# A change to a kernel

A Trainium2 kernel in Tile. Each change is traced through the code before it is run; then its result is given, and at the end why.

## The inputs

From the reference program:

~~~python
D_MODEL = 1024
BATCH = 1
SEQ = 512
DEPTH = 1
HEAD_DIM = 64
N_HEADS = D_MODEL // HEAD_DIM
ML_HEADS = N_HEADS // 4
FOX_HEADS = (N_HEADS - ML_HEADS) // 2
MOBA_HEADS = N_HEADS - ML_HEADS - FOX_HEADS
FOX_W = FOX_HEADS * HEAD_DIM
ML_W = ML_HEADS * HEAD_DIM
MOBA_W = MOBA_HEADS * HEAD_DIM
Q_BLOCK = 128
ML_CHUNK = 64
ML_CONV = 4
MOBA_BLOCK = 256
MOBA_TOPK = 3
ALIBI_MAX = 8.0
D_FF = ((8 * D_MODEL // 3 + 255) // 256) * 256
EPS = 1e-6
SPLIT_SIZES = (FOX_W, FOX_W, FOX_W, FOX_HEADS,
               ML_W, ML_W, ML_W, ML_HEADS, ML_HEADS, ML_W,
               MOBA_W, MOBA_W, MOBA_W)
IN_COLS = sum(SPLIT_SIZES)
kernel_name = 'hybrid_fox_mlstm_moba_block'
_drawn_inputs = setup_inputs
def setup_inputs(seed: int = 0) -> dict:
    key = jax.random.key(seed)
    ks = jax.random.split(key, 22)
    n = jax.random.normal
    f32 = jnp.float32
    return {
        'x': n(ks[0], (BATCH, SEQ, D_MODEL), f32),
        'c': n(ks[1], (BATCH, D_MODEL), f32),
        'w_ada': n(ks[2], (DEPTH, D_MODEL, 6 * D_MODEL), f32) * (0.5 * D_MODEL ** -0.5),
        'b_ada': n(ks[3], (DEPTH, 6 * D_MODEL), f32) * 0.01,
        'norm1_g': 1.0 + 0.02 * n(ks[4], (DEPTH, D_MODEL), f32),
        'norm2_g': 1.0 + 0.02 * n(ks[5], (DEPTH, D_MODEL), f32),
        'w_in': n(ks[6], (DEPTH, D_MODEL, IN_COLS), f32) * D_MODEL ** -0.5,
        'fox_f_bias': 2.0 + 0.1 * n(ks[7], (DEPTH, FOX_HEADS), f32),
        'fox_q_g': 1.0 + 0.02 * n(ks[8], (DEPTH, HEAD_DIM), f32),
        'fox_k_g': 1.0 + 0.02 * n(ks[9], (DEPTH, HEAD_DIM), f32),
        'ml_conv_w': n(ks[10], (DEPTH, ML_CONV, 2 * ML_W), f32) * ML_CONV ** -0.5,
        'ml_conv_b': 0.01 * n(ks[11], (DEPTH, 2 * ML_W), f32),
        'ml_i_bias': 0.1 * n(ks[12], (DEPTH, ML_HEADS), f32),
        'ml_f_bias': 3.0 + 0.1 * n(ks[13], (DEPTH, ML_HEADS), f32),
        'ml_h_g': 1.0 + 0.02 * n(ks[14], (DEPTH, ML_W), f32),
        'moba_q_g': 1.0 + 0.02 * n(ks[15], (DEPTH, HEAD_DIM), f32),
        'moba_k_g': 1.0 + 0.02 * n(ks[16], (DEPTH, HEAD_DIM), f32),
        'w_out': n(ks[17], (DEPTH, D_MODEL, D_MODEL), f32) * D_MODEL ** -0.5,
        'w_gate_up': n(ks[18], (DEPTH, D_MODEL, 2 * D_FF), f32) * D_MODEL ** -0.5,
        'w_down': n(ks[19], (DEPTH, D_FF, D_MODEL), f32) * D_FF ** -0.5,
    }
def setup_inputs(seed=0):
    import zlib
    import numpy as np
    out = dict(_drawn_inputs(seed))
    spreads = {}
    factors = {'b_ada': 5.728,
     'norm1_g': 8.0,
     'norm2_g': 8.0,
     'fox_f_bias': 8.0,
     'fox_q_g': 8.0,
     'fox_k_g': 8.0,
     'ml_conv_b': 64.0,
     'ml_i_bias': 64.0,
     'ml_f_bias': 8.0,
     'ml_h_g': 51.671,
     'moba_q_g': 8.0,
     'moba_k_g': 8.0}
    for name, (base, spread) in spreads.items():
        noise = np.random.default_rng([zlib.crc32(name.encode()), seed]).standard_normal(out[name].shape)
        drawn = base * np.exp(spread * noise) if base else spread * noise
        out[name] = __import__('jax').numpy.asarray(drawn.astype(out[name].dtype))
    for name, factor in factors.items():
        out[name] = (out[name] * factor).astype(out[name].dtype)
    return out
~~~

## The kernel

This version passes the check below.

~~~python
from contextlib import ExitStack
import concourse.bass as bass
import concourse.tile as tile
from concourse import mybir
from concourse.masks import make_identity
from concourse._compat import with_exitstack
F32 = mybir.dt.float32
F32R = mybir.dt.float32r
I32 = mybir.dt.int32
AF = mybir.ActivationFunctionType
ALU = mybir.AluOpType
AX = mybir.AxisListType
PSUM = bass.MemoryType.PSUM
P = 128
SEQ = 512
NT = SEQ // P
D = 1024
NK = D // P
DFF = 2816
NJ = DFF // P
EPS = 1e-6
NPRM = 88
NS = 4
WB = 6
WS = 4
SHK = 6
PRE = 4
FIRST = 12.5
RATE = 1.1
POST = 58
PREP = 4
LAG = 2
ADA0 = 6
OKT = (0, 1, 2, 5, 3, 4)
PTB = 2
SB = 4
BIG = 1e30
SQD = 1
WLG = 2
HFD = ()
ORD = "LWXCST"
OW = 0
OX = 0
OC = 2
OT = 3
FQ, FK, FV, FF = 0, 384, 768, 1152
MQK, MV, MO = 1158, 1670, 1934
BQ, BK, BV = 2190, 2574, 2958
@with_exitstack
def hybrid_block_kernel(
    ctx: ExitStack,
    tc: tile.TileContext,
    x, c, w_ada, b_ada, w_in, ml_h_g, w_out, w_gate_up, w_down, prm, gate_b, alibi, out,
    dbg=None,
):
    nc = tc.nc
    V, S, G, TE, SY = nc.vector, nc.scalar, nc.gpsimd, nc.tensor, nc.sync
    dbg = dbg or {}
    def dump(key, src):
        if key in dbg:
            SY.dma_start(dbg[key], src)
    cp = ctx.enter_context(tc.tile_pool(name="cp", bufs=1))
    ps = ctx.enter_context(tc.tile_pool(name="ps", bufs=1, space=PSUM))
    PSB = {"g": 4, "s": 2, "t": 2}
    def bank(tag, name):
        return ps.tile([P, 512], F32, tag=tag, name=name, bufs=PSB[tag])
    def f32(ap):
        return ap.bitcast(F32)
    ident = cp.tile([P, P], F32, name="ident")
    make_identity(nc, ident)
    ones = cp.tile([P, P], F32, name="ones")
    G.memset(ones, 1.0)
    tri = cp.tile([P, P], F32, name="tri")
    G.memset(tri, 1.0)
    G.affine_select(out=tri, in_=tri, pattern=[[1, P]], compare_op=ALU.is_ge,
                    fill=0.0, base=0, channel_multiplier=-1)
    mask = cp.tile([P, 512], F32, name="mask")
    G.memset(mask, 0.0)
    G.affine_select(out=mask[:, 384:512], in_=mask[:, 384:512], pattern=[[-1, P]],
                    compare_op=ALU.is_ge, fill=BIG, base=0, channel_multiplier=1)
    maskT = cp.tile([P, P], F32, name="maskT")
    G.memset(maskT, 0.0)
    G.affine_select(out=maskT, in_=maskT, pattern=[[1, P]], compare_op=ALU.is_ge,
                    fill=BIG, base=0, channel_multiplier=-1)
    cT = cp.tile([P, 8], F32, name="cT")
    SY.dma_start(cT, c[0].rearrange("(p k) -> p k", k=8))
    prmT = cp.tile([P, NPRM], F32, name="prmT")
    SY.dma_start(prmT, prm)
    gbias = cp.tile([P, 14], F32, name="gbias")
    SY.dma_start(gbias, gate_b.partition_broadcast(P))
    cs = cp.tile([P, 8], F32, name="cs")
    S.activation(cs, cT, AF.Silu)
    b1sc = cp.tile([P, 2, 8], F32, name="b1sc")
    V.tensor_scalar(b1sc[:, 0, :], prmT[:, 8:16], 1.0, None, op0=ALU.add)
    V.tensor_scalar(b1sc[:, 1, :], prmT[:, 32:40], 1.0, None, op0=ALU.add)
    gq8 = cp.tile([P, 2], F32, name="gq8")
    V.tensor_scalar(gq8[:, 0:1], prmT[:, 84:85], -0.125, None, op0=ALU.mult)
    V.tensor_scalar(gq8[:, 1:2], prmT[:, 86:87], -0.125, None, op0=ALU.mult)
    w_ada_v = w_ada[0].rearrange("(p k) n -> p k n", k=8)
    tiny = ctx.enter_context(tc.tile_pool(name="tiny", bufs=2))
    def rsqrt_(y, v, tag):
        shp = list(v.shape)
        sh = tiny.tile(shp, I32, tag=tag + "s", name=tag + "s")
        a = tiny.tile(shp, F32, tag=tag + "a", name=tag + "a")
        b = tiny.tile(shp, F32, tag=tag + "b", name=tag + "b")
        V.tensor_scalar(sh, v.bitcast(I32), 1, None, op0=ALU.logical_shift_right)
        V.tensor_scalar(y.bitcast(I32), sh, -1.0, float(0x5F3759DF), op0=ALU.mult, op1=ALU.add)
        for _ in range(3):
            V.scalar_tensor_tensor(a, y, -0.5, v, op0=ALU.mult, op1=ALU.mult)
            V.tensor_tensor(b, a, y, op=ALU.mult)
            V.scalar_tensor_tensor(y, b, 1.5, y, op0=ALU.add, op1=ALU.mult)
    def mm3(o, ah, al, wh, wl, start, stop):
        TE.matmul(o, ah, wh, start=start, stop=False)
        TE.matmul(o, ah, wl, start=False, stop=False)
        TE.matmul(o, al, wh, start=False, stop=stop)
    g1b = cp.tile([P, D], F32, name="g1b")
    mod2 = cp.tile([P, 2, 8], F32, name="mod2")
    actp = ctx.enter_context(tc.tile_pool(name="actp", bufs=1))
    st = ExitStack()
    def act_tile(name, dt=F32R):
        return actp.tile([P, 512], dt, tag="act", name=name, bufs=26)
    def act_pair(name):
        return act_tile(name + "h"), act_tile(name + "l")
    hnT = [act_pair(f"hn{k}") for k in range(NK)]
    yT = [None] * NK
    qkz = [act_tile(f"qkz{m}", F32) for m in range(4)]
    adp = ctx.enter_context(tc.tile_pool(name="adp", bufs=2))
    wp = ctx.enter_context(tc.tile_pool(name="wp", bufs=WB))
    def wload(src, n, name, lo=None):
        s_ = wp.tile([P, 512], F32, tag="ws", name=name + "s", bufs=WS)
        for a, o in (src if isinstance(src, list) else [(src, 0)]):
            if len(a.shape) == 3:
                w_ = a.shape[1] * a.shape[2]
                SY.dma_start(s_[:, o:o + w_].rearrange("p (a b) -> p a b", a=a.shape[1]), a)
            else:
                SY.dma_start(s_[:, o:o + a.shape[-1]], a)
        h_ = wp.tile([P, 512], F32R, tag="wh", name=name + "h")
        S.activation(h_[:, :n], s_[:, :n], AF.Copy)
        l_ = wp.tile([P, 512], F32R, tag="wl", name=name + "l")
        (lo or V).tensor_tensor(l_[:, :n], s_[:, :n], f32(h_[:, :n]), op=ALU.subtract)
        return h_, l_
    with ExitStack() as s0:
        xp = s0.enter_context(tc.tile_pool(name="xp", bufs=1))
        ap_ = s0.enter_context(tc.tile_pool(name="ap", bufs=2))
        xt = []
        ss = cp.tile([P, NT], F32, name="ss")
        v1 = cp.tile([P, NT], F32, name="v1")
        rs = cp.tile([P, NT], F32, name="rs")
        for t in range(NT):
            xx = xp.tile([P, D], F32, name=f"x{t}")
            SY.dma_start(xx, x[0, t * P:(t + 1) * P, :])
            xt.append(xx)
        for th in (slice(0, 2), slice(2, 4)):
            t0, t1 = th.start, th.start + 1
            sq = [ap_.tile([P, D], F32, tag=f"sq{i}", name=f"sq{t0 + i}", bufs=1) for i in range(2)]
            S.activation(sq[0], xt[t0], AF.Square, accum_out=ss[:, t0:t0 + 1])
            if SQD:
                V.tensor_tensor_reduce(out=sq[1], in0=xt[t1], in1=xt[t1], op0=ALU.mult, op1=ALU.add,
                                       scale=1.0, scalar=0.0, accum_out=ss[:, t1:t1 + 1])
            else:
                S.activation(sq[1], xt[t1], AF.Square, accum_out=ss[:, t1:t1 + 1])
            V.tensor_scalar(v1[:, th], ss[:, th], 1.0 / D, EPS, op0=ALU.mult, op1=ALU.add)
            rsqrt_(rs[:, th], v1[:, th], "n4")
            V.tensor_scalar(xt[t0], xt[t0], rs[:, t0:t1], None, op0=ALU.mult)
            S.activation(xt[t1], xt[t1], AF.Copy, scale=rs[:, t1:t1 + 1])
        gT = [bank("g", f"gT{m}") for m in range(4)]
        box = {}
        def st_load(kc):
            asc = ap_.tile([P, 8, P], F32, tag="asc", name=f"asc{kc}", bufs=4)
            SY.dma_start(asc, w_ada_v[:, :, D + kc * P:D + kc * P + P])
            ash = ap_.tile([P, 8, P], F32, tag="ash", name=f"ash{kc}", bufs=4)
            SY.dma_start(ash, w_ada_v[:, :, kc * P:kc * P + P])
            box["a", kc] = asc, ash
        def st_sum(kc):
            asc, ash = box["a", kc]
            a1 = ap_.tile([P, P], F32, tag="a1", name=f"a1{kc}")
            a2 = ap_.tile([P, P], F32, tag="a2", name=f"a2{kc}")
            V.tensor_scalar(a1, asc[:, 0, :], cs[:, 0:1], None, op0=ALU.mult)
            S.activation(a2, ash[:, 0, :], AF.Copy, scale=cs[:, 0:1])
            for k in range(1, 8):
                V.scalar_tensor_tensor(a1, asc[:, k, :], cs[:, k:k + 1], a1, op0=ALU.mult, op1=ALU.add)
                if k < SHK:
                    S.activation(ash[:, k, :], ash[:, k, :], AF.Copy, scale=cs[:, k:k + 1])
                    G.tensor_tensor(a2, a2, ash[:, k, :], op=ALU.add)
            box["s", kc] = a1, a2
        def st_w(kc):
            box["w", kc] = wload(w_in[0, kc * P:(kc + 1) * P, MQK:MQK + 512], 512, f"w0{kc}",
                                 G if kc % 4 < WLG else V)
        def st_px(kc):
            px = bank("s", f"px{kc}")
            for t in range(NT):
                TE.transpose(px[:, t * P:(t + 1) * P], xt[t][:, kc * P:(kc + 1) * P], ident)
            box["px", kc] = px
        def st_mod(kc):
            asc, ash = box["a", kc]
            a1, a2 = box["s", kc]
            pc = bank("t", f"pc{kc}")
            for k in range(SHK, 8):
                TE.matmul(pc[:, 1:2], ash[:, k, :], cs[:, k:k + 1], start=k == SHK, stop=False)
            TE.matmul(pc[:, 1:2], a2, ones[:, 0:1], start=SHK == 8, stop=True)
            TE.matmul(pc[:, 0:1], a1, ones[:, 0:1], start=True, stop=True)
            m1 = ap_.tile([P, 2], F32, tag="m1", name=f"m1{kc}")
            V.scalar_tensor_tensor(m1[:, 0:1], pc[:, 0:1], b1sc[:, 0, kc:kc + 1],
                                   prmT[:, 48 + kc:49 + kc], op0=ALU.add, op1=ALU.mult)
            V.tensor_tensor(m1[:, 1:2], pc[:, 1:2], prmT[:, kc:kc + 1], op=ALU.add)
            px = box["px", kc]
            hf = ap_.tile([P, 512], F32, tag="hf", name=f"hf{kc}", bufs=2)
            if kc % 8 in HFD:
                V.tensor_scalar(hf, px, m1[:, 0:1], m1[:, 1:2], op0=ALU.mult, op1=ALU.add)
            else:
                S.activation(hf, px, AF.Identity, scale=m1[:, 0:1], bias=m1[:, 1:2])
            hh, hl = hnT[kc]
            S.activation(hh, hf, AF.Copy)
            V.tensor_tensor(hl, hf, f32(hh), op=ALU.subtract)
        def st_T(kc):
            hh, hl = hnT[kc]
            wh, wl = box["w", kc]
            for part in ((wh, hh), (wl, hh), (wh, hl)):
                for m in range(4):
                    ms = slice(m * P, (m + 1) * P)
                    TE.matmul(gT[m], part[0][:, ms], part[1], start=kc == 0 and part[0] is wh and part[1] is hh,
                              stop=kc == NK - 1 and part[1] is hl)
        stages = {"L": (st_load, 0), "S": (st_sum, 0), "W": (st_w, OW), "X": (st_px, OX),
                  "C": (st_mod, OC), "T": (st_T, OT)}
        for i in range(NK + 4):
            for ch in ORD:
                f, off = stages[ch]
                if 0 <= i - off < NK:
                    f(i - off)
        for m in range(4):
            w3 = prmT[:, 76 + m:77 + m]
            cb = prmT[:, 80 + m:81 + m]
            gs_ = ap_.tile([P, 512], F32, tag="gs", name=f"gs{m}", bufs=4)
            if m % 2:
                V.tensor_copy(gs_, gT[m])
            else:
                S.activation(gs_, gT[m], AF.Copy)
            cy = ap_.tile([P, 512], F32, tag="cy", name=f"cy{m}", bufs=4)
            S.activation(cy, gs_, AF.Identity, scale=w3, bias=cb)
            for d in (1, 2, 3):
                wt = prmT[:, 64 + 4 * (3 - d) + m:65 + 4 * (3 - d) + m]
                V.scalar_tensor_tensor(cy[:, d:512], gs_[:, 0:512 - d], wt, cy[:, d:512],
                                       op0=ALU.mult, op1=ALU.add)
            S.activation(qkz[m], cy, AF.Silu)
    for m in range(4):
        dump(f"qkz{m}", qkz[m])
    hp = st.enter_context(tc.tile_pool(name="hp", bufs=1, reuse_waits="tile"))
    steps = []
    def add_group(name, kts, srcf, n, lhs, after):
        box = {}
        def load(kt):
            box["w", kt] = wload(srcf(kt), n, f"{name}w{kt}", G if kt % 2 else V)
        def half(kt, hb):
            if kt == kts[0]:
                for t in (2 * hb, 2 * hb + 1):
                    box[t] = bank("g", f"{name}{t}")
            wh, wl = box["w", kt]
            ah, al = lhs(kt)
            for t in (2 * hb, 2 * hb + 1):
                tsl = slice(t * P, (t + 1) * P)
                mm3(box[t][:, :n], ah[:, tsl], al[:, tsl], wh[:, :n], wl[:, :n],
                    kt == kts[0], kt == kts[-1])
            if kt == kts[-1] and hb == 1:
                after([box[t] for t in range(NT)])
        for kt in kts:
            steps.append((lambda kt=kt: load(kt), lambda hb, kt=kt: half(kt, hb)))
    KTS = list(range(NK))
    def hn(kt):
        return hnT[kt]
    Vm = [hp.tile([P, NT, 2, 130], F32R, tag="V", name=f"Vm{i}", bufs=4) for i in range(2)]
    for i in range(2):
        G.memset(f32(Vm[i][:, :, :, 128:130]), 1.0)
    gt = hp.tile([P, NT, 14], F32, name="gt")
    ng = [P, NT, 10]
    Fc = hp.tile(ng, F32, name="Fc")
    ar = hp.tile(ng, F32, name="ar")
    em = hp.tile([P, NT, 4], F32, name="em")
    RW = hp.tile([P, 512], F32R, name="RW")
    G.memset(f32(RW[0:64, :]), 0.0)
    sel = hp.tile([64, 4, P], F32R, name="sel")
    AL = hp.tile([64, 512], F32R, name="AL")
    def row_constants():
        self_ = hp.tile([P, 512], F32, tag="P1", name="self_", bufs=SB)[0:64, :]
        sv = self_.rearrange("p (h e) -> p h e", h=4)
        G.memset(self_, 1.0)
        for r0 in (0, 32):
            for sg_ in (1, -1):
                G.affine_select(out=sv[r0:r0 + 32], in_=sv[r0:r0 + 32], pattern=[[sg_, 4], [0, P]],
                                compare_op=ALU.is_ge, fill=0.0, base=0, channel_multiplier=-sg_)
        V.tensor_copy(sel, sv)
        al = hp.tile([P, 512], F32, tag="P1", name="al", bufs=SB)
        SY.dma_start(al[0:6, :], alibi)
        S.activation(AL[0:6, :], al[0:6, :], AF.Copy)
        V.tensor_tensor(AL[32:38, :], al[0:6, :], f32(AL[0:6, :]), op=ALU.subtract)
    def after_a(pA):
        for t in range(NT):
            V.tensor_tensor(gt[:, t, :], pA[t][:, 256:270], gbias, op=ALU.add)
        for t in range(NT):
            for i in range(2):
                src = pA[t][:, i * P:(i + 1) * P].rearrange("p (h e) -> p h e", h=2)
                S.activation(Vm[i][:, t, :, 0:64], src, AF.Copy)
                V.tensor_tensor(Vm[i][:, t, :, 64:128], src, f32(Vm[i][:, t, :, 0:64]), op=ALU.subtract)
    def gates_1():
        fx = gt[:, :, 4:14]
        lf, u_, z_, z2, pl = (hp.tile(ng, F32, name=n) for n in ("lf", "u_", "z_", "z2", "pl"))
        V.scalar_tensor_tensor(u_, fx, -1.0, fx, op0=ALU.mult, op1=ALU.max)
        S.activation(u_, u_, AF.Exp, scale=-1.0)
        V.tensor_scalar(z_, u_, 2.0, None, op0=ALU.add)
        V.reciprocal(z_, z_)
        V.tensor_tensor(z_, z_, u_, op=ALU.mult)
        V.tensor_tensor(z2, z_, z_, op=ALU.mult)
        V.tensor_scalar(pl, z2, 1.0 / 17.0, None, op0=ALU.mult)
        for kk in range(7, 0, -1):
            V.scalar_tensor_tensor(pl, pl, 1.0 / (2 * kk + 1), z2, op0=ALU.add, op1=ALU.mult)
        V.scalar_tensor_tensor(pl, pl, 1.0, z_, op0=ALU.add, op1=ALU.mult)
        V.tensor_scalar(lf, fx, 0.0, None, op0=ALU.min)
        V.scalar_tensor_tensor(lf, pl, -2.0, lf, op0=ALU.mult, op1=ALU.add)
        pre = hp.tile([P, 2, 10], F32, name="pre")
        V.tensor_tensor(pre[:, 0, :], lf[:, 0, :], lf[:, 1, :], op=ALU.add)
        V.tensor_tensor(pre[:, 1, :], pre[:, 0, :], lf[:, 2, :], op=ALU.add)
        return lf, pre
    def gates_2(lf, pre):
        pF = bank("t", "pF")
        for t in range(NT):
            o = pF[:, t * 10:(t + 1) * 10]
            TE.matmul(o, tri, lf[:, t, :], start=True, stop=t == 0)
            if t:
                TE.matmul(o, ones, lf[:, 0, :] if t == 1 else pre[:, t - 2, :], start=False, stop=True)
        V.tensor_copy(Fc, pF[:, 0:40].rearrange("p (t g) -> p t g", t=NT))
        V.tensor_tensor(ar[:, :, 0:4], gt[:, :, 0:4], Fc[:, :, 0:4], op=ALU.subtract)
        V.tensor_copy(ar[:, :, 4:10], Fc[:, :, 4:10])
    def gates_3():
        pR = bank("t", "pR")
        for t in range(NT):
            TE.transpose(pR[0:10, t * P:(t + 1) * P], ar[:, t, :], ident)
        rr = hp.tile([P, 512], F32, tag="P1", name="rr", bufs=SB)
        V.tensor_copy(rr[0:10, :], pR[0:10, :])
        Mr = hp.tile([P, 512], F32, tag="P1", name="Mr", bufs=SB)[0:4, :]
        V.tensor_tensor_scan(Mr, rr[0:4, :], rr[0:4, :], 0.0, op0=ALU.max, op1=ALU.max)
        S.activation(RW[0:4, :], Mr, AF.Copy)
        V.tensor_tensor(RW[32:36, :], Mr, f32(RW[0:4, :]), op=ALU.subtract)
        S.activation(RW[64:74, :], rr[0:10, :], AF.Copy)
        rh = hp.tile([P, 512], F32, tag="P1", name="rh", bufs=SB)
        V.tensor_copy(rh[0:10, :], f32(RW[64:74, :]))
        V.tensor_tensor(RW[96:106, :], rr[0:10, :], rh[0:10, :], op=ALU.subtract)
        return Mr
    def gates_4(Mr):
        pM = bank("t", "pM")
        for t in range(NT):
            TE.transpose(pM[:, t * 4:(t + 1) * 4], Mr[:, t * P:(t + 1) * P], ident[0:4, 0:4])
        V.tensor_tensor(em, Fc[:, :, 0:4], pM[:, 0:16].rearrange("p (t g) -> p t g", t=NT), op=ALU.add)
        S.activation(em, em, AF.Exp, scale=-1.0)
    def ada_half(c0, name, bias):
        acc = adp.tile([P, 512], F32, tag="aacc", name=name, bufs=1)
        for k in range(8):
            s_ = adp.tile([P, 512], F32, tag="ast", name=f"{name}s{k}", bufs=2)
            SY.dma_start(s_, w_ada_v[:, k, c0:c0 + 512])
            if k == 0:
                V.tensor_scalar(acc, s_, cs[:, 0:1], None, op0=ALU.mult)
            else:
                V.scalar_tensor_tensor(acc, s_, cs[:, k:k + 1], acc, op0=ALU.mult, op1=ALU.add)
            yield
        if bias:
            s_ = adp.tile([P, 512], F32, tag="ast", name=f"{name}b", bufs=2)
            SY.dma_start(s_[0:1, :], b_ada[:, c0:c0 + 512])
            V.tensor_tensor(acc[0:1, :], acc[0:1, :], s_[0:1, :], op=ALU.add)
        yield
        return acc
    def ada_row(c0, dst, name):
        for hf_ in range(2):
            acc = yield from ada_half(c0 + 512 * hf_, f"{name}{hf_}", True)
            pb = bank("t", f"{name}p{hf_}")
            TE.matmul(pb, ones, acc, start=True, stop=True)
            S.activation(dst[:, 512 * hf_:512 * hf_ + 512], pb, AF.Copy)
    def ada_col(c0, name, idx):
        m = mod2[:, idx, :]
        for hf_ in range(2):
            acc = yield from ada_half(c0 + 512 * hf_, f"{name}{hf_}", False)
            pb = bank("t", f"{name}p{hf_}")
            for k in range(4):
                TE.matmul(pb[:, k:k + 1], acc[:, k * P:(k + 1) * P], ones[:, 0:1], start=True, stop=True)
            h4 = slice(4 * hf_, 4 * hf_ + 4)
            b_ = b1sc[:, 1, h4] if idx == 0 else prmT[:, 24 + 4 * hf_:28 + 4 * hf_]
            V.tensor_tensor(m[:, h4], pb[:, 0:4], b_, op=ALU.add)
        if idx == 0:
            V.tensor_tensor(m, m, prmT[:, 56:64], op=ALU.mult)
    def ada_all():
        yield from ada_row(2 * D, g1b, "g1")
        yield from ada_col(4 * D, "sc2", 0)
        yield from ada_col(3 * D, "sh2", 1)
    ada = ada_all()
    MIX = [hp.tile([P, 512], F32R, name=f"MIX{i}") for i in range(NS)]
    K1 = [hp.tile([P, 512], F32R, name=f"K1{i}") for i in range(NS)]
    Q2 = [hp.tile([P, 512], F32R, name=f"Q2{i}") for i in range(NS)]
    K2 = [hp.tile([P, 512], F32R, name=f"K2{i}") for i in range(NS)]
    for i in range(NS):
        G.memset(f32(Q2[i][64:66, :]), 1.0)
    slot_no = [0]
    def pairt(name):
        return hp.tile([P, 512], F32R, tag="pair", name=name, bufs=4)
    def cpd(dst, src):
        SY.dma_start(f32(dst), f32(src))
    def stack(qh, ql, kh, kl, bias=None):
        ops = []
        for j in range(2):
            js = slice(64 * j, 64 * j + 64)
            i_ = slot_no[0] = (slot_no[0] + 1) % NS
            mix, k1, q2, k2 = MIX[i_], K1[i_], Q2[i_], K2[i_]
            cpd(mix[0:64, :], qh[js, :])
            cpd(mix[64:128, :], ql[js, :])
            cpd(k1[0:64, :], kh[js, :])
            cpd(k1[64:128, :], kh[js, :])
            cpd(q2[0:64, :], qh[js, :])
            cpd(k2[0:64, :], kl[js, :])
            if bias is not None:
                bt, b0 = bias(j)
                cpd(k2[64:65, :], bt[b0:b0 + 1, :])
                cpd(k2[65:66, :], bt[b0 + 32:b0 + 33, :])
            ops.append((mix, k1, q2, k2))
        return ops
    def split_chunk(ci, src, eng):
        yT[ci] = act_pair(f"y{ci}")
        yh, yl = yT[ci]
        S.activation(yh, src, AF.Copy)
        eng.tensor_tensor(yl, src, f32(yh), op=ALU.subtract)
    gmo = hp.tile([P, NT, 256], F32, name="gmo")
    def after_e(pE):
        hgb = hp.tile([P, 256], F32, tag="rsq", name="hgb", bufs=2)
        SY.dma_start(hgb, ml_h_g.partition_broadcast(P))
        for t in range(NT):
            S.activation(gmo[:, t, :], pE[t][:, 0:256], AF.Tanh, scale=0.5)
            G.tensor_scalar(gmo[:, t, :], gmo[:, t, :], 0.5, 0.5, op0=ALU.mult, op1=ALU.add)
            G.tensor_tensor(gmo[:, t, :], gmo[:, t, :], hgb, op=ALU.mult)
    NSLOT = 80
    at = {i: [] for i in range(-10, NSLOT)}
    def plan_mlstm(pr, s0):
        b = {}
        def prep():
            zq, zk = qkz[pr], qkz[2 + pr]
            qh, ql, kh, kl = (pairt(f"m{n}{pr}") for n in ("qh", "ql", "kh", "kl"))
            S.activation(qh, zq, AF.Copy)
            G.tensor_tensor(ql, zq, f32(qh), op=ALU.subtract)
            S.activation(kh, zk, AF.Copy, scale=0.125)
            V.scalar_tensor_tensor(kl, zk, 0.125, f32(kh), op0=ALU.mult, op1=ALU.subtract)
            b["ops"] = stack(qh, ql, kh, kl)
            b["num"] = hp.tile([P, NT, 2, 64], F32, tag="num", name=f"num{pr}", bufs=2)
            b["den"] = tiny.tile([P, NT, 2], F32, tag="den", name=f"den{pr}", bufs=2)
        def front(j, kt):
            h = 2 * pr + j
            mix, k1, q2, k2 = b["ops"][j]
            if kt == 0:
                b["mb"] = mb = bank("t", f"mb{h}")
                TE.matmul(mb, sel[:, h, :], RW[0:64, :], start=True, stop=True)
                b["smh", j] = hp.tile([P, 1664], F32R, tag="PTh", name=f"smh{h}", bufs=PTB)
                b["sml", j] = hp.tile([P, 1664], F32R, tag="PTl", name=f"sml{h}", bufs=PTB)
            mb, smh, sml = b["mb"], b["smh", j], b["sml", j]
            n = 512 - P * kt
            q0 = kt * P
            sb = bank("s", f"ms{h}{kt}")
            TE.matmul(sb[:, :n], k1[:, q0:q0 + P], mix[:, q0:], start=True, stop=False)
            TE.matmul(sb[:, :n], k2[0:64, q0:q0 + P], q2[0:64, q0:], start=False, stop=True)
            ac = ar[:, kt, h:h + 1]
            E = hp.tile([P, 512], F32, tag="P1", name=f"E{h}{kt}", bufs=SB)
            V.scalar_tensor_tensor(E[:, 0:P], mb[:, q0:q0 + P], ac, maskT,
                                   op0=ALU.subtract, op1=ALU.max)
            S.activation(E[:, 0:P], E[:, 0:P], AF.Exp, scale=-1.0)
            if n > P:
                S.activation(E[:, P:n], mb[:, q0 + P:], AF.Exp, scale=-1.0, bias=ac)
            sm = hp.tile([P, 512], F32, tag="P1", name=f"sm{h}{kt}", bufs=SB)
            V.tensor_tensor(sm[:, :n], sb[:, :n], E[:, :n], op=ALU.mult)
            dst = slice(512 * kt, 512 * kt + n)
            S.activation(smh[:, dst], sm[:, :n], AF.Copy)
            G.tensor_tensor(sml[:, dst], sm[:, :n], f32(smh[:, dst]), op=ALU.subtract)
        def pv(j, q2_):
            h = 2 * pr + j
            smh, sml, num, den = b["smh", j], b["sml", j], b["num"], b["den"]
            ob = bank("t", f"mo{h}{q2_}")
            for qq in range(2):
                qt = 2 * q2_ + qq
                oo = ob[:, 130 * qq:130 * qq + 130]
                for part in (smh, sml):
                    for kt in range(qt + 1):
                        blk = slice(384 * kt + P * qt, 384 * kt + P * qt + P)
                        TE.matmul(oo, part[:, blk], Vm[pr][:, kt, j, :],
                                  start=kt == 0 and part is smh, stop=kt == qt and part is sml)
            ov = ob[:, 0:260].rearrange("p (a e) -> p a e", a=2)
            ts_ = slice(2 * q2_, 2 * q2_ + 2)
            nl = hp.tile([P, 2, 64], F32, tag="nl", name=f"nl{h}{q2_}", bufs=2)
            S.activation(nl, ov[:, :, 64:128], AF.Copy)
            V.tensor_tensor(num[:, ts_, j, :], ov[:, :, 0:64], nl, op=ALU.add)
            V.tensor_copy(den[:, ts_, j], ov[:, :, 128])
        def post_1():
            num, den = b["num"], b["den"]
            bc = [P, NT, 2, 64]
            ab = tiny.tile([P, NT, 2], F32, tag="ab", name=f"ab{pr}")
            V.scalar_tensor_tensor(ab, den, -1.0, den, op0=ALU.mult, op1=ALU.max)
            V.tensor_tensor(ab, ab, em[:, :, 2 * pr:2 * pr + 2], op=ALU.max)
            V.reciprocal(ab, ab)
            V.tensor_tensor(num, num, ab.unsqueeze(3).to_broadcast(bc), op=ALU.mult)
            hsq = hp.tile(bc, F32, tag="yp", name=f"hsq{pr}", bufs=2)
            S.activation(hsq, num, AF.Square)
            hv = tiny.tile([P, NT, 2], F32, tag="hv", name=f"hv{pr}")
            hr = tiny.tile([P, NT, 2], F32, tag="hr", name=f"hr{pr}")
            V.tensor_reduce(hv, hsq, axis=AX.X, op=ALU.add)
            V.tensor_scalar(hv, hv, 1.0 / 64, EPS, op0=ALU.mult, op1=ALU.add)
            rsqrt_(hr, hv, "n8")
            V.tensor_tensor(num, num, hr.unsqueeze(3).to_broadcast(bc), op=ALU.mult)
            ym = num.rearrange("p t h e -> p t (h e)")
            V.tensor_tensor(ym, ym, gmo[:, :, pr * P:(pr + 1) * P], op=ALU.mult)
            b["ym"] = ym
        def post_2():
            pt = bank("t", f"myt{pr}")
            for t in range(NT):
                TE.transpose(pt[:, t * P:(t + 1) * P], b["ym"][:, t, :], ident)
            split_chunk(3 + pr, pt, V)
        at[s0 - 3].append(prep)
        for j in range(2):
            for kt in range(NT):
                at[s0 + 4 * j + kt].append(lambda j=j, kt=kt: front(j, kt))
            at[s0 + 4 * j + 3].append(lambda j=j: pv(j, 0))
            at[s0 + 4 * j + 5].append(lambda j=j: pv(j, 1))
        at[POST + pr].append(post_1)
        at[POST + pr + 3].append(post_2)
    proj = {}
    def add_qkv(nm, c0, pr):
        def after(gg):
            raw = hp.tile([P, NT, 4, 64], F32, tag="raw", name=f"{nm}raw{pr}", bufs=2)
            vt = hp.tile([P, NT * 256], F32R, tag="V", name=f"{nm}v{pr}", bufs=4,
                         padded_shape=[P, NT * 260]).rearrange("p (t b e) -> p t b e", t=NT, b=4)
            ssq = tiny.tile([P, NT, 4], F32, tag="ssq", name=f"{nm}ssq{pr}")
            rst = tiny.tile([P, NT, 4], F32, tag="rst", name=f"{nm}rst{pr}")
            for t in range(NT):
                src = gg[t][:, 0:256].rearrange("p (h e) -> p h e", h=4)
                S.activation(raw[:, t], src, AF.Copy)
                vs = gg[t][:, 256:384].rearrange("p (b e) -> p b e", b=2)
                S.activation(vt[:, t, 0:4:3, :], vs, AF.Copy)
                V.tensor_tensor(vt[:, t, 1:3, :], vs, f32(vt[:, t, 0:4:3, :]), op=ALU.subtract)
                sq = hp.tile([P, 4, 64], F32, tag="rsq", name=f"{nm}sq{pr}{t}", bufs=2)
                S.activation(sq, raw[:, t], AF.Square)
                V.tensor_reduce(ssq[:, t, :], sq, axis=AX.X, op=ALU.add)
            V.tensor_scalar(ssq, ssq, 1.0 / 64, EPS, op0=ALU.mult, op1=ALU.add)
            rsqrt_(rst, ssq, "n16")
            G.tensor_tensor(raw, raw, rst.unsqueeze(3).to_broadcast([P, NT, 4, 64]), op=ALU.mult)
            proj[nm, pr] = raw, vt
        add_group(f"{nm}{pr}", KTS, lambda kt: w_in[0, kt * P:(kt + 1) * P, c0:c0 + 1152].rearrange(
            "p (s n) -> p s n", s=3)[:, :, pr * P:(pr + 1) * P], 384, hn, after)
    def blkview(tl, qt):
        full = tl[:, P * qt:P * qt + 1]
        ap = [list(full.ap[0]), [384, qt + 1], [1, P]]
        return bass.AP(tensor=full.tensor, offset=full.offset, ap=ap)
    def plan_softmax(nm, pr, s0, gq, gk, brow, ci):
        b = {}
        def prep(i):
            raw, vt = proj[nm, pr]
            gcol, lab = ((gq, "q"), (gk, "k"))[i]
            pt = bank("t", f"{nm}{lab}t{pr}")
            for t in range(NT):
                TE.transpose(pt[:, t * P:(t + 1) * P],
                             raw[:, t, 2 * i:2 * i + 2, :].rearrange("p a e -> p (a e)"), ident)
            hi, lo = pairt(f"{nm}{lab}h{pr}"), pairt(f"{nm}{lab}l{pr}")
            S.activation(hi, pt, AF.Copy, scale=gcol)
            V.scalar_tensor_tensor(lo, pt, gcol, f32(hi), op0=ALU.mult, op1=ALU.subtract)
            b[lab] = hi, lo
            if i == 1:
                b["ops"] = stack(*b["q"], *b["k"], bias=lambda j: brow(2 * pr + j))
                b["yp"] = hp.tile([P, 512], F32, tag="yp", name=f"{nm}yp{pr}", bufs=2)
        def front(j, qt):
            h = 2 * pr + j
            mix, k1, q2, k2 = b["ops"][j]
            n = (qt + 1) * P
            qs = slice(qt * P, (qt + 1) * P)
            sb = bank("s", f"{nm}s{h}{qt}")
            TE.matmul(sb[:, :n], mix[:, qs], k1[:, :n], start=True, stop=False)
            TE.matmul(sb[:, :n], q2[0:66, qs], k2[0:66, :n], start=False, stop=True)
            mn = tiny.tile([P, 1], F32, tag="mn", name=f"{nm}mn{h}{qt}", bufs=4)
            V.tensor_tensor_reduce(out=sb[:, :n], in0=sb[:, :n], in1=mask[:, 512 - n:512],
                                   op0=ALU.add, op1=ALU.min, scale=1.0, scalar=3e38, accum_out=mn)
            p1 = hp.tile([P, 512], F32, tag="P1", name=f"{nm}p1{h}{qt}", bufs=SB)
            ls = tiny.tile([P, 1], F32, tag="ls", name=f"{nm}ls{h}{qt}", bufs=4)
            S.activation(p1[:, :n], sb[:, :n], AF.Exp, scale=-1.0, bias=mn, accum_out=ls)
            V.reciprocal(ls, ls)
            G.tensor_scalar(p1[:, :n], p1[:, :n], ls, 1.0, op0=ALU.mult, op1=ALU.mult)
            b["p", j, qt] = p1
        def back(j, qt):
            h = 2 * pr + j
            if qt == 0:
                b["pth", j] = hp.tile([P, 1664], F32R, tag="PTh", name=f"{nm}pth{h}", bufs=PTB)
                b["ptl", j] = hp.tile([P, 1664], F32R, tag="PTl", name=f"{nm}ptl{h}", bufs=PTB)
            p1 = b["p", j, qt]
            pt = bank("t", f"{nm}pt{h}{qt}")
            for kt in range(qt + 1):
                TE.transpose(pt[:, kt * P:(kt + 1) * P], p1[:, kt * P:(kt + 1) * P], ident)
            src = pt[:, :(qt + 1) * P].rearrange("p (k e) -> p k e", e=P)
            dh, dl = blkview(b["pth", j], qt), blkview(b["ptl", j], qt)
            S.activation(dh, src, AF.Copy)
            V.tensor_tensor(dl, src, f32(dh), op=ALU.subtract)
        def pv(j):
            h = 2 * pr + j
            js = slice(64 * j, 64 * j + 64)
            yp, vt = b["yp"], proj[nm, pr][1]
            pth, ptl = b["pth", j], b["ptl", j]
            ob = bank("t", f"{nm}o{h}")
            for part in (pth, ptl):
                for kt in range(NT):
                    lv = vt[:, kt, 2 * j:2 * j + 2, :].rearrange("p a e -> p (a e)")
                    TE.matmul(ob[:, kt * P:], lv, part[:, 512 * kt:384 * kt + 512],
                              start=kt == 0 and part is pth, stop=kt == NT - 1 and part is ptl)
            os_ = slice(64 - 64 * j, 128 - 64 * j)
            S.activation(yp[js, :], ob[os_, :], AF.Copy)
            V.tensor_tensor(yp[js, :], ob[js, :], yp[js, :], op=ALU.add)
            if j == 1:
                dump(f"y{ci}", yp)
                split_chunk(ci, yp, G if ci < 7 else V)
        at[s0 - PREP].append(lambda: prep(0))
        at[s0 - PREP + 1].append(lambda: prep(1))
        for j in range(2):
            for qt in range(NT):
                at[s0 + 4 * j + qt].append(lambda j=j, qt=qt: front(j, qt))
                at[s0 + 4 * j + qt + LAG].append(lambda j=j, qt=qt: back(j, qt))
            at[s0 + 4 * j + 3 + LAG + 1].append(lambda j=j: pv(j))
    x1 = []
    def add_x1(t, hf_, pb, eng):
        hs = slice(512 * hf_, 512 * hf_ + 512)
        tm = hp.tile([P, 512], F32, tag="P1", name=f"ot{t}{hf_}", bufs=SB)
        V.tensor_tensor(tm, pb, g1b[:, hs], op=ALU.mult)
        eng.tensor_tensor(x1[t][hf_], x1[t][hf_], tm, op=ALU.add)
    def wo(kc, hf_):
        return w_out[0, kc * P:(kc + 1) * P, 512 * hf_:512 * hf_ + 512]
    def load_x1():
        x1.extend([[act_tile(f"x1{t}{b}", F32) for b in range(2)] for t in range(NT)])
        for b in range(2):
            for t in range(NT):
                SY.dma_start(x1[t][b], x[0, t * P:(t + 1) * P, 512 * b:512 * b + 512])
    def after_o(hf_):
        def f(gg):
            for t in range(NT):
                add_x1(t, hf_, gg[t], G)
        return f
    add_group("A", KTS, lambda kt: [(w_in[0, kt * P:(kt + 1) * P, MV:MV + 264], 0),
                                    (w_in[0, kt * P:(kt + 1) * P, FF:FF + 6], 264)], 270, hn, after_a)
    add_qkv("F", FQ, 0)
    add_qkv("F", FQ, 1)
    add_qkv("F", FQ, 2)
    for pr in range(3):
        add_qkv("B", BQ, pr)
    add_group("E", KTS, lambda kt: w_in[0, kt * P:(kt + 1) * P, MO:MO + 256], 256, hn, after_e)
    for hf_ in range(2):
        add_group(f"o{hf_}", OKT, lambda kt, hf_=hf_: wo(kt, hf_), 512, lambda kt: yT[kt], after_o(hf_))
    gs = {}
    row_constants()
    def g12():
        gs["lf"] = gates_1()
    def g3():
        gates_2(*gs["lf"])
    def g4():
        gs["M"] = gates_3()
    plan_mlstm(0, 0)
    plan_mlstm(1, 8)
    for i in range(3):
        plan_softmax("F", i, 16 + 8 * i, gq8[:, 0:1], prmT[:, 85:86], lambda h: (RW, 68 + h), i)
    for i in range(3):
        plan_softmax("B", i, 40 + 8 * i, gq8[:, 1:2], prmT[:, 87:88], lambda h: (AL, h), 5 + i)
    queue = []
    for i in sorted(at):
        queue += [(i + k / len(at[i]), f) for k, f in enumerate(at[i])]
    extra = {8: [g12], 9: [g3], 10: [g4], 11: [lambda: gates_4(gs["M"])],
             len(steps) - 2 * len(OKT) + 2: [load_x1]}
    def attend(now):
        while queue and (now is None or queue[0][0] <= (now - FIRST) * RATE):
            queue.pop(0)[1]()
    for j in range(PRE):
        steps[j][0]()
    for j, (load, half) in enumerate(steps):
        if j + PRE < len(steps):
            steps[j + PRE][0]()
        attend(j)
        half(0)
        attend(j + 0.5)
        for f in extra.get(j, []):
            f()
        half(1)
        if j >= ADA0:
            next(ada, None)
    for _ in ada:
        pass
    late = {}
    for kc in (6, 7):
        for hf_ in range(2):
            late[kc, hf_] = wload(wo(kc, hf_), 512, f"ol{kc}{hf_}", G if hf_ else V)
    lk = sorted({kc for kc, _ in late})
    attend(None)
    for t in range(NT):
        tsl = slice(t * P, (t + 1) * P)
        pbs = [bank("g", f"ol{t}{hf_}") for hf_ in range(2)]
        for kc in lk:
            for hf_ in range(2):
                wh, wl = late[kc, hf_]
                yh, yl = yT[kc]
                mm3(pbs[hf_], yh[:, tsl], yl[:, tsl], wh, wl, kc == lk[0], kc == lk[-1])
        for hf_ in range(2):
            add_x1(t, hf_, pbs[hf_], V)
    for t in range(NT):
        for b in range(2):
            dump(f"x1{t}{b}", x1[t][b])
    st.close()
    fp = ctx.enter_context(tc.tile_pool(name="fp", bufs=1, reuse_waits="tile"))
    ss2 = fp.tile([P, NT, 2], F32, name="ss2")
    v2 = fp.tile([P, NT], F32, name="v2")
    r2 = fp.tile([P, NT], F32, name="r2")
    g2b = fp.tile([P, D], F32, name="g2b")
    h2 = [act_pair(f"h2{k}") for k in range(NK)]
    for hb in range(2):
        tt = (2 * hb, 2 * hb + 1)
        th = slice(2 * hb, 2 * hb + 2)
        xn = [fp.tile([P, D], F32, tag=f"xn{i}", name=f"xn{t}") for i, t in enumerate(tt)]
        for i, t in enumerate(tt):
            for b in range(2):
                S.activation(xn[i][:, 512 * b:512 * b + 512], x1[t][b], AF.Square,
                             accum_out=ss2[:, t, b:b + 1])
        V.tensor_tensor(v2[:, th], ss2[:, th, 0], ss2[:, th, 1], op=ALU.add)
        V.tensor_scalar(v2[:, th], v2[:, th], 1.0 / D, EPS, op0=ALU.mult, op1=ALU.add)
        rsqrt_(r2[:, th], v2[:, th], "n2")
        for i, t in enumerate(tt):
            for b in range(2):
                V.tensor_scalar(xn[i][:, 512 * b:512 * b + 512], x1[t][b], r2[:, t:t + 1], None,
                                op0=ALU.mult)
        tsl = slice(256 * hb, 256 * hb + 256)
        for kp in range(NK // 2):
            px = bank("s", f"p2{hb}{kp}")
            hf = fp.tile([P, 512], F32, tag="hf2", name=f"hf2{hb}{kp}", bufs=2)
            for kk in range(2):
                kc = 2 * kp + kk
                for i in range(2):
                    TE.transpose(px[:, (2 * kk + i) * P:(2 * kk + i + 1) * P],
                                 xn[i][:, kc * P:(kc + 1) * P], ident)
                o = slice(256 * kk, 256 * kk + 256)
                sc_, sh_ = mod2[:, 0, kc:kc + 1], mod2[:, 1, kc:kc + 1]
                if kk:
                    V.tensor_scalar(hf[:, o], px[:, o], sc_, sh_, op0=ALU.mult, op1=ALU.add)
                else:
                    S.activation(hf[:, o], px[:, o], AF.Identity, scale=sc_, bias=sh_)
                S.activation(h2[kc][0][:, tsl], hf[:, o], AF.Copy)
                V.tensor_tensor(h2[kc][1][:, tsl], hf[:, o], f32(h2[kc][0][:, tsl]), op=ALU.subtract)
    gu_v = w_gate_up[0].rearrange("p (b n) -> p b n", b=2)
    aT = [(fp.tile([P, 512], F32R, name=f"ah{j}"), fp.tile([P, 512], F32R, name=f"al{j}"))
          for j in range(NJ)]
    ada2 = ada_row(5 * D, g2b, "g2")
    def glu(j, gate, up):
        sg = fp.tile([P, 512], F32, tag="sg", name=f"sg{j}", bufs=2)
        if isinstance(gate, tuple):
            for g_, u_, o in zip(gate, up, (slice(0, 256), slice(256, 512))):
                S.activation(sg[:, o], g_[:, 0:256], AF.Silu)
                V.tensor_tensor(sg[:, o], u_[:, 0:256], sg[:, o], op=ALU.mult)
        else:
            S.activation(sg, gate, AF.Silu)
            V.tensor_tensor(sg, up, sg, op=ALU.mult)
        S.activation(aT[j][0], sg, AF.Copy)
        G.tensor_tensor(aT[j][1], sg, f32(aT[j][0]), op=ALU.subtract)
    def wgu(kc, j0, n):
        return gu_v[kc * P:(kc + 1) * P, :, j0 * P:j0 * P + n]
    for j, tags in ((0, "gggg"), (1, "sstt")):
        ws = [wload([(wgu(2 * k, j, P), 0), (wgu(2 * k + 1, j, P), 256)], 512, f"fw{j}{k}")
              for k in range(NK // 2)]
        bb = [bank(tg, f"f{j}{i}") for i, tg in enumerate(tags)]
        for hb in range(2):
            hs = slice(256 * hb, 256 * hb + 256)
            for kc in range(NK):
                wh, wl = ws[kc // 2]
                hh, hl = h2[kc]
                for i in range(2):
                    o = bb[2 * hb + i][:, 0:256]
                    cs_ = slice(256 * (kc % 2) + i * P, 256 * (kc % 2) + (i + 1) * P)
                    TE.matmul(o, wh[:, cs_], hh[:, hs], start=kc == 0, stop=False)
                    TE.matmul(o, wh[:, cs_], hl[:, hs], start=False, stop=False)
                    TE.matmul(o, wl[:, cs_], hh[:, hs], start=False, stop=kc == NK - 1)
        glu(j, (bb[0], bb[2]), (bb[1], bb[3]))
    for jp in range(1, NJ // 2):
        tags = ("s", "s", "t", "t") if jp % 2 == 0 else ("g", "g", "g", "g")
        bb = [bank(tg, f"f{jp}{i}") for i, tg in enumerate(tags)]
        for kc in range(NK):
            wh, wl = wload(wgu(kc, 2 * jp, 256), 512, f"fw{jp}{kc}")
            hh, hl = h2[kc]
            for i in range(4):
                cs_ = slice(i * P, (i + 1) * P)
                TE.matmul(bb[i], wh[:, cs_], hh, start=kc == 0, stop=False)
                TE.matmul(bb[i], wh[:, cs_], hl, start=False, stop=False)
                TE.matmul(bb[i], wl[:, cs_], hh, start=False, stop=kc == NK - 1)
        for i in range(2):
            glu(2 * jp + i, bb[i], bb[2 + i])
        for _ in range(3):
            next(ada2, None)
    for hf_ in range(2):
        hs = slice(512 * hf_, 512 * hf_ + 512)
        tags = ("s", "s", "t", "t") if hf_ == 1 else ("g", "g", "g", "g")
        gg = [bank(tg, f"d{hf_}{t}") for t, tg in enumerate(tags)]
        for j in range(NJ):
            wh, wl = wload(w_down[0, j * P:(j + 1) * P, hs], 512, f"dw{hf_}{j}")
            for t in range(NT):
                tsl = slice(t * P, (t + 1) * P)
                mm3(gg[t], aT[j][0][:, tsl], aT[j][1][:, tsl], wh, wl, j == 0, j == NJ - 1)
        for t in range(NT):
            ot = fp.tile([P, 512], F32, tag="sg", name=f"fo{hf_}{t}", bufs=2)
            V.tensor_tensor(ot, gg[t], g2b[:, hs], op=ALU.mult)
            V.tensor_tensor(ot, ot, x1[t][hf_], op=ALU.add)
            SY.dma_start(out[0, t * P:(t + 1) * P, hs], ot)
_SMALL = ["norm1_g", "norm2_g", "ml_conv_w", "ml_conv_b"]
def _layout(inputs):
    import numpy as np
    got = {n: np.ascontiguousarray(inputs[n]) for n in
           ("x", "c", "w_ada", "b_ada", "w_in", "ml_h_g", "w_out", "w_gate_up", "w_down")}
    rows = [inputs["b_ada"]] + [inputs[n] for n in _SMALL]
    for n in ("fox_q_g", "fox_k_g", "moba_q_g", "moba_k_g"):
        rows += [inputs[n], inputs[n]]
    flat = np.concatenate([np.asarray(r).reshape(-1) for r in rows])
    got["prm"] = np.ascontiguousarray(flat.reshape(NPRM, P).T)
    got["gate_b"] = np.concatenate([np.asarray(inputs[n]).reshape(1, -1)
                                    for n in ("ml_i_bias", "ml_f_bias", "fox_f_bias")], axis=1)
    slopes = np.exp2(-8.0 * np.arange(1, 7, dtype=np.float32) / 6).astype(np.float32)
    got["alibi"] = np.ascontiguousarray(-slopes[:, None] * np.arange(SEQ, dtype=np.float32)[None, :])
    return got
def kernel(**inputs):
    import concourse.bacc as _bacc
    import concourse.tile as _tile
    from concourse import mybir as _mybir
    from concourse.bass_utils import run_bass_kernel_spmd as _run
    nc = _bacc.Bacc("TRN2", target_bir_lowering=False, num_devices=1,
                    dynamic_dma_scratch_size=1024)
    arrays, args = {}, []
    for name, a in _layout(inputs).items():
        arrays[f"in_{name}_dram"] = a
        args.append(nc.dram_tensor(f"in_{name}_dram", a.shape, _mybir.dt.from_np(a.dtype), kind="ExternalInput").ap())
    args.append(nc.dram_tensor("out_0_dram", (1, SEQ, D), _mybir.dt.float32, kind="ExternalOutput").ap())
    with _tile.TileContext(nc) as tc:
        hybrid_block_kernel(tc, *args)
    r = _run(nc, [arrays], core_ids=[0])
    return r.results[0]["out_0_dram"]
~~~

## The check

Each version is built for the chip and then run in the instruction-level simulator with its race detector on. The run must end, and the outputs must be finite and agree with the reference within bounds. A version can fail by a data race, a semaphore race, a deadlock, NaN or inf, wrong values, a read of memory that it has not written, or a refusal by the build. The simulator fills memory that was never written with NaN and refuses most reads of bytes that still belong to an earlier tile. Tile gives a tile its slot at its first write; tiles of one tag take their slots in the order in which the code first writes them, while other ready work may be reordered; a deadlock over slots is found when the kernel is built.

## Change 1, to the kernel above

~~~diff
--- before.py
+++ after.py
@@ -35,17 +35,37 @@
 PTB = 2
 SB = 4
 BIG = 1e30
+ORDER1 = 1
 SQD = 1
 WLG = 2
 HFD = ()
 ORD = "LWXCST"
 OW = 0
-OX = 0
+OX = 1
 OC = 2
 OT = 3
 FQ, FK, FV, FF = 0, 384, 768, 1152
 MQK, MV, MO = 1158, 1670, 1934
 BQ, BK, BV = 2190, 2574, 2958
+class _InOrder:
+    def __init__(self, tc, eng, on):
+        self._tc, self._eng, self._on, self._last = tc, eng, on, None
+    def __getattr__(self, name):
+        f = getattr(self._eng, name)
+        def call(*a, **k):
+            r = f(*a, **k)
+            ins = getattr(r, "ins", None)
+            if ins is None or not self._on[0]:
+                self._last = None
+            else:
+                if self._last is not None:
+                    self._tc.add_manual_dep(
+                        ins, self._last.name,
+                        mybir.DependencyInfo(mybir.DependencyClass.NoSync, mybir.DependencyReason.DATA),
+                        reason="issue order")
+                self._last = ins
+            return r
+        return call
 @with_exitstack
 def hybrid_block_kernel(
     ctx: ExitStack,
@@ -56,6 +76,8 @@
     nc = tc.nc
     V, S, G, TE, SY = nc.vector, nc.scalar, nc.gpsimd, nc.tensor, nc.sync
     dbg = dbg or {}
+    in_order = [ORDER1]
+    V, S, G, TE, SY = (_InOrder(tc, e, in_order) for e in (V, S, G, TE, SY))
     def dump(key, src):
         if key in dbg:
             SY.dma_start(dbg[key], src)
@@ -244,6 +266,7 @@
             S.activation(qkz[m], cy, AF.Silu)
     for m in range(4):
         dump(f"qkz{m}", qkz[m])
+    in_order[0] = 0
     hp = st.enter_context(tc.tile_pool(name="hp", bufs=1, reuse_waits="tile"))
     steps = []
     def add_group(name, kts, srcf, n, lhs, after):
~~~

### Trace

1. The hunks, in order.
   - The constants gain `ORDER1 = 1`, and `OX` goes from 0 to 1. This moves `st_px`, PSUM tag "s" (2 banks), one loop trip later.
   - A class `_InOrder` is added. It forwards engine calls and ties each instruction to the previous one on that wrapper by a NoSync edge.
   - In the kernel, `V, S, G, TE, SY` are rebound to wrappers that share the list `in_order`.
   - After the first phase, `in_order[0] = 0` switches the edges off. No shape, slice or operand changes.

2. The wrapper's mechanics. `call` runs the real method first, then reads `ins` from its result. The first call finds `_last` None and only stores it. The second call passes its own instruction as the first argument and `self._last.name` as the second. Once the flag is 0, any call sets `_last` to None and adds nothing, so no edge enters the second phase. `__getattr__` is reached only for names that the wrapper lacks; `_tc`, `_eng`, `_on` and `_last` are set in `__init__`. Every use of V, S, G, TE or SY in the kernel is a method call, `(lo or V).tensor_tensor` included. `make_identity(nc, ident)` uses `nc` directly, so it gets no edge. Its producer dependency to the transposes is still tracked, because `ident` is an ordinary tile.

3. Could the NoSync edge take away a needed wait? The accumulation in `st_sum` reads and writes `a1` on VectorE, call after call, and the Trainium skill's VectorE page says that the pipeline drain does not by itself make a same-engine read after write safe. The new call only adds an edge after the method has been traced. Data dependencies come from the tile accesses of the method itself, and no printed line removes them. The edge class is the one offered for adding a particular order. An issue order laid over tracked data dependencies leaves no access less ordered than before.

4. The sharper question: with every engine held to code order, can an instruction wait for a slot whose last reader comes later in code order? Previously an independent reader could be moved ahead; now it cannot be moved ahead of earlier code on its own engine. So each rotating tag needs a hand run of trip i of `ORD = "LWXCST"`: L(i), W(i), X(i-1), C(i-2), S(i), T(i-3).

5. Tag "s", 2 banks.
   - Trip 0 has no X. Trip 1 writes `px0`. Trip 2 writes `px1`, then C(0) reads `px0`.
   - Trip 3: X(2) needs a third tile, hence the slot of `px0`. Its reader, the ScalarE `hf` activation of C(0), stands in trip 2, which is earlier.
   - Trip 8: X(7) needs the slot of `px5`, read by C(5) in trip 7.
   - Trip 9: X is out of range, and C(7) reads `px7`.

   With OX at 0, X(2) in trip 2 would have needed `px0` free while C(0) came after it in the same trip, and C(0)'s matmuls would have queued behind X(2) on TensorE. The move to 1 removes exactly that cycle. This tag closes on the order X(i-1) against C(i-3).

6. Tags "a1" and "a2", 2 slots each. S(0) and S(1) fill them. In trip 2, C(0) reads `a1`/`a2` of 0 through the `ones` matmuls, and then S(2) writes the third pair. C precedes S in `ORD`, so VectorE's write of `a1` for 2 waits on a TensorE matmul whose own inputs come from trip 0. The same holds at trip 7: C(5), then S(7). VectorE works in C before it reaches S, and those `m1` operations need `pc`, `b1sc` and `prmT`, all written earlier in the code; no loop forms.

7. Tags "asc" and "ash", 4 slots. L(4) in trip 4 needs `ash0`, last read by `st_mod(0)` in trip 2 through `for k in range(SHK, 8)`, and `asc0`, read by S(0) in trip 0. L(7) needs the slots of 3: `ash3` is last read in trip 5, `asc3` in trip 3. The DMA queue may stall, but only on earlier work.

8. Weights. "ws" has 4 slots, and each is released by the copy and the subtraction inside the same `wload`. "wh"/"wl" have 6: W(6) in trip 6 needs w0, read by T(0) in trip 3; W(7) needs w1, read in trip 4. VectorE or GpSimd performs the low-part subtraction after the ScalarE copy that stands one line above.

9. The rest of the phase.
   - "t" (2 banks), "m1" and "hf" (2 each) are written and read within one `st_mod`.
   - "sq0" and "sq1" have 1 slot each and no later reader.
   - `rsqrt_` temporaries turn over twice within their own calls.
   - `gT` takes the four "g" banks, read at the end into "gs" and "cy", 4 slots for 4 tiles.
   - "act" has 26 slots for 16 halves plus 4 `qkz`.

   Each waits only backwards in code order.

10. Is the data flow still right with X later? `st_mod(kc)` uses `box["px", kc]` in trip kc+2, set in trip kc+1. `st_T(kc)` in trip kc+3 uses `hnT[kc]` and `box["w", kc]`, both set. The loop runs trips 0 to 11, so T(7) runs in trip 10. Neither a missing key nor an unwritten tile appears.

11. PSUM bits: in `pc`, column 1 finishes its group (k = 6, 7, `a2`) before column 0 starts one. The Trainium skill's PSUM page says that a starting matmul clears written bits but not data, so the finished column survives. `gT[m]` start once, at kc 0 with `wh`,`hh`, each in its own bank. TensorE order equals code order, so no group is cut.

12. The direction of the edge: the later instruction is passed whole and the earlier one by name. Taken as "the first argument follows the named one", code order is a consistent order of all five chains and all data edges, so the graph stays acyclic. The opposite reading would contradict data dependencies at once; the printed lines give no cause for it.

13. Weighing: no data, bounds or space change was found. The riskiest new access is the transposes' write of `px` in X(i-1) under strict TensorE order. It is closed by `OX = 1`, which places C(i-3) a full trip earlier. What remains is the builder's reading of the added edges. The forecast is that the version builds without a slot cycle and gives the same values.

Verdict before the run: it passes the check (chance of passing: 88 in 100).

### Result

The version passed the check.

## Why change 1 passed

A near version deadlocked:

~~~text
DeadlockException: Deadlock detected!
Tile px2_274 (needed by I-275, InstMatmult from kernel.py::56) is waiting for a slot of tag 's' of pool 'ps' (bufs=2); all of that tag's slots are held by px0_202, px1_238.
Tile ash4_374 (needed by I-375, InstDMACopy from kernel.py::194) is waiting for a slot of tag 'ash' of pool 'ap' (bufs=4); all of that tag's slots are held by ash0_194, ash1_230, ash2_266, ash3_314.
Tile asc6_492 (needed by I-493, InstDMACopy from kernel.py::192) is waiting for a slot of tag 'asc' of pool 'ap' (bufs=4); all of that tag's slots are held by asc2_264, asc3_312, asc4_372, asc5_432.
[cut]
~~~

From that version to this one:

~~~diff
--- before.py
+++ after.py
@@ -42,5 +42,5 @@
 ORD = "LWXCST"
 OW = 0
-OX = 0
+OX = 1
 OC = 2
 OT = 3
@@ -78,5 +78,5 @@
     dbg = dbg or {}
     in_order = [ORDER1]
-    V, S, G, TE = (_InOrder(tc, e, in_order) for e in (V, S, G, TE))
+    V, S, G, TE, SY = (_InOrder(tc, e, in_order) for e in (V, S, G, TE, SY))
     def dump(key, src):
         if key in dbg:
~~~

The first phase now holds each engine to code order, so a tile's wait for a slot is safe if the slot's last access, read or write, stands earlier in the code; a later access closes a cycle if it depends on the waiting write or on work queued behind it. Tag "s" has two banks, and that is where it could most easily have broken. With `OX = 1` and `ORD = "LWXCST"`, `st_px(2)` runs in trip 3, while `st_mod(0)`, which reads `px0`, runs in trip 2; the slot therefore frees before it is needed.

The near version has `OX = 0`. There `st_px(2)` comes in trip 2 just before `st_mod(0)`. The message says so: `px2_274` waits for tag 's', held by `px0_202` and `px1_238`. The transposes into `px2` sit ahead of the `pc` matmuls of `st_mod(0)` on TensorE, and those matmuls feed `m1`, which the `hf` activation needs before it can read `px0`. That closes a cycle. The `ash4_374` and `asc6_492` lines are likely consequences: `ash0` is released by the `st_mod(0)` matmuls.

The second line that differs also puts SY in order. It adds edges among DMA starts, and under the same backward-only test it closes: `st_load(4)` comes in trip 4, after the last reads of `ash0` in trip 2. The rule comes from the code and the message.

On a chip. No chip run of this version is shown, and a pass in the simulator leaves that open.

The trace in hindsight. The forecast was right. Step 5 decided it: it ran tag "s" trip by trip and derived the `OX = 0` cycle that the message shows.

Step 6 holds: C precedes S in `ORD`, so the TensorE matmul of trip 2 on which VectorE's write of `a1` for 2 waits stands earlier in the code, and its numbers stand. Step 9 says "`rsqrt_` temporaries turn over twice within their own calls"; each call takes one tile of each of the three tags, so over the two calls both slots are filled once and nothing turns over. Three smaller details are also inexact, without effect on the verdict: in step 2 the wrappers are also passed as values (`G if kc % 4 < WLG else V`) before a method of theirs is called; in step 8 the ScalarE copy stands two lines above the subtraction; and in step 9 `gT` is read into "gs" only, while "cy" is made from `gs_`.

Step 12 rested on a guess about the argument direction of `add_manual_dep`; the clean build agrees with its reading.

To carry over. When engines are pinned to code order, check for each rotating tag that the last access, read or write, of the slot being reused stands earlier in the code than the new tile's first write, counting accesses that wait on other work of the writing engine.
